# A change to a kernel

A Trainium2 kernel in raw Bass. Each change is traced through the code before it is run; then its result is given, and at the end why.

## The inputs

From the reference program:

~~~python
D_MODEL = 1024
BATCH = 1
SEQ = 1024
DEPTH = 1
DEC_BATCH = 8
DEC_SEQ = 8
PAST_LEN = 4096
PAGE_SIZE = 128
GLA_HEADS = 4
GLA_DV = D_MODEL // (2 * GLA_HEADS)
GLA_DK = GLA_DV // 2
GLA_GATE_RANK = 16
GLA_GATE_NORMALIZER = 16.0
GLA_CHUNK = 64
DIFF_HEADS = 4
DIFF_DV = D_MODEL // (2 * DIFF_HEADS)
DIFF_DH = DIFF_DV // 2
ROPE_THETA = 10000.0
Q_BLOCK = 128
_FF_RAW = -(-8 * D_MODEL // 3)
D_FF = -(-_FF_RAW // 256) * 256
PLE_DIM = 256
EPS = 1e-6
GLA_WIDTH = GLA_HEADS * GLA_DV
DIFF_WIDTH = DIFF_HEADS * DIFF_DV
MIX_WIDTH = GLA_WIDTH + DIFF_WIDTH
IN_SIZES = (GLA_HEADS * GLA_DK, GLA_HEADS * GLA_DK, GLA_WIDTH, GLA_WIDTH, GLA_GATE_RANK,
            DIFF_HEADS * 2 * DIFF_DH, DIFF_HEADS * 2 * DIFF_DH, DIFF_WIDTH)
IN_WIDTH = sum(IN_SIZES)
kernel_name = 'hybrid_gla_diffattn_step'
F32 = jnp.float32
_drawn_inputs = setup_inputs
def setup_inputs(seed: int = 0) -> dict:
    key = jax.random.key(seed)
    ks = iter(jax.random.split(key, 40))
    n_pages = PAST_LEN // PAGE_SIZE
    n_pool = (DEC_BATCH * n_pages * 5) // 4
    def nrm(shape, scale):
        return jax.random.normal(next(ks), shape, F32) * scale
    def gain(shape):
        return 1.0 + 0.05 * jax.random.normal(next(ks), shape, F32)
    perm = jax.random.permutation(next(ks), n_pool)
    page_table = perm[:DEC_BATCH * n_pages].reshape(DEC_BATCH, n_pages).astype(jnp.int32)
    return {
        'x_prompt': nrm((BATCH, SEQ, D_MODEL), 1.0),
        'x_sample': nrm((DEC_BATCH, DEC_SEQ, D_MODEL), 1.0),
        'p_prompt': nrm((DEPTH, BATCH, SEQ, PLE_DIM), 1.0),
        'p_sample': nrm((DEPTH, DEC_BATCH, DEC_SEQ, PLE_DIM), 1.0),
        'cache_k': nrm((DEPTH, n_pool, PAGE_SIZE, DIFF_HEADS, 2, DIFF_DH), 1.0),
        'cache_v': nrm((DEPTH, n_pool, PAGE_SIZE, DIFF_HEADS, DIFF_DV), 1.0),
        'state_gla': nrm((DEPTH, DEC_BATCH, GLA_HEADS, GLA_DK, GLA_DV), 1.0),
        'page_table': page_table,
        'attn_norm_g': gain((DEPTH, D_MODEL)),
        'w_in': nrm((DEPTH, D_MODEL, IN_WIDTH), D_MODEL ** -0.5),
        'w_gk2': nrm((DEPTH, GLA_GATE_RANK, GLA_HEADS * GLA_DK), GLA_GATE_RANK ** -0.5),
        'b_gk': nrm((DEPTH, GLA_HEADS * GLA_DK), 0.1),
        'q_norm_g': gain((DEPTH, DIFF_DH)),
        'k_norm_g': gain((DEPTH, DIFF_DH)),
        'lam_params': nrm((DEPTH, 4, DIFF_DH), 0.1),
        'gla_norm_g': gain((DEPTH, GLA_DV)),
        'diff_norm_g': gain((DEPTH, DIFF_DV)),
        'w_out': nrm((DEPTH, MIX_WIDTH, D_MODEL), MIX_WIDTH ** -0.5),
        'ffn_norm_g': gain((DEPTH, D_MODEL)),
        'w_ffn_gate': nrm((DEPTH, D_MODEL, D_FF), D_MODEL ** -0.5),
        'w_ffn_up': nrm((DEPTH, D_MODEL, D_FF), D_MODEL ** -0.5),
        'w_ffn_down': nrm((DEPTH, D_FF, D_MODEL), D_FF ** -0.5),
        'ple_norm_g': gain((DEPTH, D_MODEL)),
        'w_ple_gate': nrm((DEPTH, D_MODEL, D_MODEL), D_MODEL ** -0.5),
        'w_ple_proj': nrm((DEPTH, PLE_DIM, D_MODEL), PLE_DIM ** -0.5),
    }
def setup_inputs(seed=0):
    import zlib
    import numpy as np
    out = dict(_drawn_inputs(seed))
    spreads = {}
    factors = {'gla_norm_g': 3.152, 'ple_norm_g': 24.559, 'q_norm_g': 3.163, 'diff_norm_g': 3.203}
    for name, (base, spread) in spreads.items():
        noise = np.random.default_rng([zlib.crc32(name.encode()), seed]).standard_normal(out[name].shape)
        drawn = base * np.exp(spread * noise) if base else spread * noise
        out[name] = __import__('jax').numpy.asarray(drawn.astype(out[name].dtype))
    for name, factor in factors.items():
        out[name] = (out[name] * factor).astype(out[name].dtype)
    return out
~~~

## The kernel

This version passes the check below. Parts that the changes do not touch are left out, as marked.

~~~python
import math
from contextlib import ExitStack
import numpy as np
import concourse.bass as bass
from concourse import mybir
F32 = mybir.dt.float32
F32R = mybir.dt.float32r
I32 = mybir.dt.int32
ALU = mybir.AluOpType
ACT = mybir.ActivationFunctionType
AX = mybir.AxisListType
P = 128
D = 1024
NP = 1024
DB, DS = 8, 8
NS = DB * DS
# ... lines 17 to 26 left out
POOL = DB * NPG * 5 // 4
EPS = 1e-6
CHUNKS = [(0, 512), (512, 512), (NP, NS)]
TT = NP // P + 1
# ... lines 31 to 37 left out
for _name, _n in (("ident", P), ("tri", P), ("neg", 3 * P), ("pair", P), ("ones", P), ("past", 120), ("seq", NS),
                  ("row_seq", DB), ("merge", 32), ("sub0", 1), ("sub1", 1)):
# ... lines 40 to 481 left out
def gla_memory(m):
# ... lines 483 to 498 left out
    m.qblk, o = m.at("gla_qblk", o, [P, H, DB, NS])
# ... lines 500 to 504 left out
    m.s0, o = m.at("gla_s0", o, [P, 2, DB, DV])
    m.dec, o = m.at("gla_dec", o, [P, 2, 16])
    m.blk, o = m.at("gla_blk", o, [P, DB, NS])
    m.vblk, o = m.at("gla_vblk", o, [NS, 2, DB, DV])
# ... lines 509 to 514 left out
def gla(nc, io, m, ps, scr, sems):
# ... lines 516 to 537 left out
    with nc.Block() as block:
# ... lines 539 to 567 left out
        def _(gp):
# ... lines 569 to 575 left out
            for b in range(DB):
# ... lines 577 to 599 left out
        def _(act):
# ... lines 601 to 620 left out
            for pr in range(2):
# ... lines 622 to 625 left out
                act.activation(m.dec[:, pr, 8:8 + DB], m.b[:, pr, NP + DS - 1:NP + NS:DS], ACT.Exp
# ... lines 627 to 664 left out
        def _(pe):
# ... lines 666 to 732 left out
            for h in range(H):
                out = o_bank(0)[0:NS, h * DV:h * DV + DV]
                pe.matmul(out, m.atms[:, h, :], m.gvs[:, h * DV:h * DV + DV], start=True, stop=False)
                for b in range(DB):
                    ins = pe.matmul(out, m.qblk[:, h, b, :], m.s0[:, h // 2, b, :], start=False, stop=b == DB - 1)
# ... lines 738 to 758 left out
        def _(dve):
# ... lines 760 to 771 left out
            for pr in range(2):
# ... lines 773 to 786 left out
                dve.tensor_tensor(m.dq[:, pr, NP:NP + NS].rearrange("p (c n) -> p c n", n=DS), v,
                                  v[:, :, DS // 2 - 1:DS // 2].broadcast_to([P, DB, DS]), ALU.subtract
# ... lines 789 to 827 left out
            for pr in range(2):
                v = m.b[:, pr, NP:NP + NS].rearrange("p (c n) -> p c n", n=DS)
                dve.tensor_tensor(m.t2[:, pr, 0:NS].rearrange("p (c n) -> p c n", n=DS),
                                  v[:, :, DS - 1:DS].broadcast_to([P, DB, DS]), v, ALU.subtract
# ... lines 832 to 847 left out
            dve.wait_ge(s["blk_set"], 1 + DB)
            for h in range(H):
                r = slice(DK * (h % 2), DK * (h % 2) + DK)
                pr = h // 2
                dve.tensor_tensor(m.qblk[r, h], m.blk[r], m.t1[r, pr:pr + 1, 2 * NS:3 * NS].broadcast_to([DK, DB, NS]),
# ... lines 853 to 858 left out
                                  ).then_inc(s["s_masked"], 1)
            dve.wait_ge(s["v_loaded"], 32)
            def spread_v(h):
                dve.tensor_tensor(m.vblk[:, h % 2], m.gvs[:, h * DV:h * DV + DV].unsqueeze(1).broadcast_to([NS, DB, DV]),
                                  const(m, "row_seq")[0:NS].unsqueeze(2).broadcast_to([NS, DB, DV]), ALU.mult
                                  ).then_inc(s["s_vblk"], 1)
            spread_v(0)
            spread_v(1)
            dve.wait_ge(s["og_psq"], 1)
            dve.tensor_reduce(m.og_ss[:, 0:TT - 1, :].rearrange("p j h -> p (j h)"),
                              squares(0).rearrange("p (g v) -> p g v", v=DV), AX.X, ALU.add).then_inc(s["og_ss"], 1)
            dve.wait_ge(s["s_o"], 1)
            for pr in range(2):
                dve.tensor_tensor(m.s0[:, pr], m.s0[:, pr],
                                  m.dec[:, pr, 8:8 + DB].unsqueeze(2).broadcast_to([P, DB, DV]), ALU.mult
                                  ).then_inc(s["s_scaled"], 1)
            dve.wait_ge(s["s_scaled"], 2)
            for h in range(H):
                r = slice(DK * (h % 2), DK * (h % 2) + DK)
                pr = h // 2
                dve.wait_ge(s["s_state"], h + 1)
                dve.tensor_tensor(m.s0[r, pr], m.s0[r, pr],
                                  dense[1][r, 0:2, :].rearrange("p a (b v) -> p (a b) v", v=DV), ALU.add
                                  ).then_inc(s["s_added"], 1)
                if h + 2 < H:
                    spread_v(h + 2)
            dve.wait_ge(s["s_ocopied"], 1)
            last = m.og[0:NS, TT - 1, :]
            dve.tensor_tensor(squares(1), last, last, ALU.mult).then_inc(s["og_sq"], 1)
            dve.wait_ge(s["og_sq"], 1)
            dve.tensor_reduce(m.og_ss[0:NS, TT - 1, :], squares(1).rearrange("p (g v) -> p g v", v=DV), AX.X, ALU.add
                              ).then_inc(s["og_ss"], 1)
            dve.wait_ge(s["og_rstd"], 2)
            v = last.rearrange("p (h v) -> p h v", v=DV)
            dve.tensor_tensor(v, v, m.og_ss[0:NS, TT - 1, :].unsqueeze(2).broadcast_to([NS, H, DV]), ALU.mult
                              ).then_inc(s["og_normed"], 1)
            dve.wait_ge(s["gate_done"], 1)
            for j in range(TT):
                w = tokens_of(j)
                dve.wait_ge(s["o_turned"], j + 1)
                v = m.g[:, gate_of:gate_of + H, j * P:j * P + w]
                dve.tensor_tensor(v, v, misc[j % 2].rearrange("p (h t) -> p h t", t=P)[:, :, 0:w], ALU.mult
                                  ).then_inc(s["o_gated"], 1)
def attention_memory(m):
    o = O_RAW
    m.ap, o = m.at("att_p", o, [P, 2, 2, NP])
    m.wt, o = m.at("att_wt", o, [P, NP])
    ak1, o = m.at("att_k1", o, [P, 2, NP // 2])
    m.pts, o = m.at("dec_pt", o, [P, 2, 4, P])
    m.pg, o = m.at("dec_p", o, [P, 2, 4 * PAGE])
    assert o == O_RB, o
    m.av, o = m.at("att_v", o, [P, TT - 1, H * DV])
    m.vs, o = m.at("dec_new_v", o, [P, H * DV])
    ak0, o = m.at("att_k0", o, [P, 2, NP // 2])
    m.aq, o = m.at("att_q", o, [P, QR, 2, P])
    m.ak = (ak0, ak1)
    m.kr, o = m.at("dec_k", o, [P, KR, 4, H * P])
    m.vr, o = m.at("dec_v", o, [P, VR, 4, H * P])
    m.kts, o = m.at("dec_new_k", o, [P, H, NS])
    m.qs, o = m.at("dec_q", o, [P, H, NS])
    m.ptn, o = m.at("dec_ptn", o, [P, P])
    m.sc, o = m.at("att_small", o, [P, 80])
    m.osc, o = m.at("dec_osc", o, [P, DV])
    m.lamp, o = m.at("lam_prod", o, [P, 2, DK])
    assert o <= O_U + 4 * TB, o
    o = O_U + 8 * TB + 32
    m.ss, o = m.at("dec_s", o, [P, PAST + NS])
    m.kt, o = m.at("dec_kt", o, [P, 2, H, 4 * PAGE])
    m.os, o = m.at("dec_os", o, [32, DB, DV])
    m.lam, o = m.at("lam", o, [P, 4, DK])
    o = O_U + KT * TB + 32 + 38400
    m.a_o, o = m.at("att_o", o, [P, TT, H * DV])
    m.mg = m.small[:, 64:64 + KT]
    m.a_ss, o = m.at("att_o_ss", o, [P, TT, H])
    m.qb, o = m.at("dec_qb", o, [P, 2, H, 32])
    m.pn, o = m.at("dec_pn", o, [P, P])
    m.junk, o = m.at("att_o_sq", o, [P, DV])
    m.table, o = m.at("page_ids", o, [1, DB * NPG], I32)
    assert o <= END, o
KR, VR, QR, PRE = 4, 4, 4, 3
# ... lines 939 to 944 stand in the diff
HALVES = 2 * NU + 3
def blocks_of(n):
    return UNITS[n][1] + 1
def pieces_of(n):
    return 1 if blocks_of(n) <= 4 else 2
def pieces_before(n):
    return sum(pieces_of(k) for k in range(n))
class Ring:
    SLOTS = 3
    def __init__(self):
        self.index, self.emptied, self.owners = {}, {}, []
        count = {"act": 0, "dve": 0}
        def use(key, owner):
            self.index[key] = len(self.owners)
            count[owner] += 1
            self.emptied[key] = count[owner]
            self.owners.append((owner, count[owner]))
        for t in range(STEPS):
            if t < NKV:
                for h in range(H):
                    use(("keys", t, h), "act" if h < 3 else "dve")
            b, last = divmod(t - LAG - NG, NG)
            if last == 0 and 0 <= b < DB:
                use(("merge", b), "act")
            v = t - LAG
            if 0 <= v < NKV:
# ... lines 971 to 977 stand in the diff
        return self.index[key] % self.SLOTS
    def filled(self, key):
        return self.index[key] + 1
    def before(self, key):
        r = self.index[key] - self.SLOTS
        return self.owners[r] if r >= 0 else None
def load_pages(eng, m, cache, ring, slot, sem, n):
    for p in range(4):
        page = eng.value_load(m.table[0:1, 4 * n + p:4 * n + p + 1], min_val=0, max_val=POOL - 1)
        eng.dma_start(ring[:, slot, p:p + 1, :], cache[bass.ds(page, 1)].rearrange("o t f -> t o f")).then_inc(sem, 16)
def load_keys(eng, m, scr, h, part, sem):
    c, r = divmod(part, 2)
    eng.dma_start(m.ak[h % 2][DK * r:DK * r + DK, c, :], scr["kT"][h, r, DK * c:DK * c + DK, :]).then_inc(sem, 16)
def load_queries(eng, m, scr, n, sem):
    h, i = UNITS[n]
    for r in range(2):
        eng.dma_start(m.aq[DK * r:DK * r + DK, n % QR], scr["qT"][h, i]).then_inc(sem, 16)
def attention(nc, io, m, ps, scr, sems):
    names = ("lam_in lam_step scored mask_done max_done neg_max exp_done rcp_done w_done turned wt_copied o_done o_copied "
             "ln_done rstd_done normed")
    s = {n: sems("p3_" + n) for n in names.split()}
    names = ("new_in new_v_in zero_done qb_ready ring_filled ring_act ring_dve s_full s_taken mx negm exp_done "
             "expn_done pv_done final scale_set")
    d = {n: sems("p4_" + n) for n in names.split()}
    k_in = [sems(f"p3_k_in{h}") for h in range(H)]
    q_in = [sems(f"p3_q_in{r}") for r in range(QR)]
    k_page_in = [sems(f"p4_k_in{r}") for r in range(KR)]
    v_page_in = [sems(f"p4_v_in{r}") for r in range(VR)]
    w_out_in = [sems(f"p5_w_in{u}") for u in range(2)]
    os_stored = sems("p4_os_stored")
    w_out_scaled, gain_set = sems("p5_w_scaled"), sems("p5_gain_set")
    ident = const(m, "ident")
    ring = Ring()
    bank = lambda n: ps["all"][:, n, :]
    ring_bank = lambda key: bank(2 + ring.slot(key))
    W_BANK, S_BANK, O_BANK = bank(5), bank(6), bank(7)
    score_banks = ps["all"][:, 0:2, :]
    SC = DK ** -0.5
    mx_p, neg_p, sums, rcp = (m.sc[:, 4 * k:4 * k + 4].rearrange("p (u c) -> p u c", u=2) for k in range(4))
    neg_lam = m.sc[:, 20:21]
    mx, esum, ssum, cs, negm = (m.sc[:, 24:33], m.sc[:, 34:52].rearrange("p (u g) -> p u g", u=2), m.sc[:, 52:54],
                                m.sc[:, 54:56], m.sc[:, 56:58])
    def shown(i):
        return i // 2 + 1
    def score_view(i):
        return score_banks[:, :, 0:shown(i) * P]
    def diagonal(i):
        a = (shown(i) - 1) * P
        return score_banks[:, :, a:a + P]
    def mask(i):
        a, _ = CONST_COLS["neg"]
        a += P if i % 2 == 0 else 0
        return m.consts[:, a:a + 2 * P].rearrange("p (b n) -> p b n", b=2)
    with nc.Block() as block:
        @block.sync
        def _(sp):
            sp.dma_start(m.qs[:, :, :], scr["qS"].rearrange("h p t -> p h t")).then_inc(d["new_in"], 16)
            sp.dma_start(m.kts[:, :, :], scr["kS"].rearrange("h p t -> p h t")).then_inc(d["new_in"], 16)
            sp.dma_start(m.lam[:, :, :], io["lam_params"].broadcast_to([P, 4, DK])).then_inc(s["lam_in"], 16)
            for n in range(PRE, KR):
                load_pages(sp, m, io["cache_k"], m.kr, n, k_page_in[n], n)
            sp.dma_start(m.vs[0:NS, :], io["new_v_sample"]).then_inc(d["new_v_in"], 16)
            first_of = {1: KR, 2: KR + 17, 3: KR + 33}
            for n in range(KR, NKV):
                sp.wait_ge(d["ring_filled"], ring.filled(("keys", n - KR, H - 1)))
                load_pages(sp, m, io["cache_k"], m.kr, n % KR, k_page_in[n % KR], n)
                for h, first in first_of.items():
                    if first <= n < first + 4:
                        if h >= 2 and n == first:
                            sp.wait_ge(s["scored"], 2 * 8 * (h - 1))
                        load_keys(sp, m, scr, h, n - first, k_in[h])
                unit = n // 2 + 1
                if n % 2 == 0 and QR <= unit < NU:
                    sp.wait_ge(s["scored"], 2 * (unit - QR) + 2)
                    load_queries(sp, m, scr, unit, q_in[unit % QR])
            sp.wait_ge(s["o_done"], NU)
            for u in range(2):
                sp.dma_start(m.raw[:, u], io["w_out"].rearrange("o (k p) n -> p (o k) n", p=P)[:, :, u * P:u * P + P]
                             ).then_inc(w_out_in[u], 16)
            sp.wait_ge(d["ring_act"], ring.emptied["merge", DB - 1])
# ... lines 1058 to 1074 left out
        def _(act):
# ... lines 1076 to 1078 left out
            def prompt_exps(k):
                if not 0 <= k < 2 * NU:
                    return
                n, c = divmod(k, 2)
# ... lines 1083 to 1107 left out
            def exps(v):
                b, g = divmod(v, NG)
# ... lines 1110 to 1118 left out
                if g == 0:
                    if b:
                        act.wait_ge(d["ring_filled"], ring.filled(("new_p", b - 1)))
                    act.activation(m.pn[:, 0:NS], m.ss[:, PAST:PAST + NS], ACT.Exp, scale=SC,
                                   bias=negm[:, b % 2:b % 2 + 1], accum_out=esum[:, b % 2, NG:NG + 1]
# ... lines 1124 to 1127 left out
            for t in range(STEPS):
                v = t - LAG
                n, c = divmod(t, 2)
                first_group = 0 <= v < NKV and v % NG == 0
# ... lines 1132 to 1147 left out
                if t >= LAG + NG and (t - LAG - NG) % NG == 0:
                    copy_os((t - LAG - NG) // NG)
# ... lines 1150 to 1157 left out
        def _(pe):
            def prompt_scores(k):
                if k >= 2 * NU:
                    return
                n, c = divmod(k, 2)
                (h, i), u = UNITS[n], UNITS[n][0] % 2
                if n % 8 == 0 and c == 0 and h:
                    pe.wait_ge(k_in[h], 64)
                if c == 0 and n >= QR:
                    pe.wait_ge(q_in[n % QR], 32 * (n // QR))
                if k:
                    pe.wait_ge(s["exp_done"], k)
                for r in range(2):
                    rows = slice(DK * r, DK * r + DK)
                    ins = pe.matmul(score_banks[:, r, 0:shown(i) * P], m.aq[rows, n % QR, c, :],
                                    m.ak[u][rows, c, 0:shown(i) * P], start=True, stop=True)
                ins.then_inc(s["scored"], 1)
# ... lines 1175 to 1200 left out
                key = ("keys", t, h)
                emptied(key)
                for p in range(4):
                    ins = pe.transpose(ring_bank(key)[:, p * P:p * P + P], m.kr[:, t % KR, p, h * P:h * P + P], ident)
                ins.then_inc(d["ring_filled"], 1)
            def score(k):
                b, g = divmod(k, NG)
                pe.wait_ge(d["ring_act"], ring.emptied["keys", k, 2])
                pe.wait_ge(d["ring_dve"], ring.emptied["keys", k, 3])
                if g == 0:
                    pe.wait_ge(d["qb_ready"], 2 * b + 2)
                if k:
                    pe.wait_ge(d["s_taken"], k)
                for h in range(H):
                    ins = pe.matmul(S_BANK[32 * h:32 * h + 32, :], m.qb[:, b % 2, h, :], m.kt[:, k % 2, h, :],
                                    start=True, stop=True, tile_position=(0, 32 * h))
                ins.then_inc(d["s_full"], 1)
            def score_new(b):
                if b == 0:
                    pe.wait_ge(d["new_in"], 32)
                key = ("new_s", b)
                emptied(key)
                for h in range(H):
                    ins = pe.matmul(ring_bank(key)[32 * h:32 * h + 32, 0:NS], m.qb[:, b % 2, h, :], m.kts[:, h, :],
                                    start=True, stop=True, tile_position=(0, 32 * h))
                ins.then_inc(d["ring_filled"], 1)
            def turn_new_p(b):
                pe.wait_ge(d["expn_done"], b + 1)
                emptied(("new_p", b))
                pe.transpose(ring_bank(("new_p", b))[:, 0:P], m.pn[:, :], ident).then_inc(d["ring_filled"], 1)
            def turn_p(v):
                pe.wait_ge(d["exp_done"], v + 1)
                emptied(("p", v))
                for p in range(4):
                    ins = pe.transpose(ring_bank(("p", v))[:, p * P:p * P + P], m.pg[:, v % 2, p * P:p * P + P], ident)
                ins.then_inc(d["ring_filled"], 1)
            def values(v):
                b, g = divmod(v, NG)
                if g == 0:
                    pe.wait_ge(d["ring_dve"], ring.emptied["new_p", b])
                    if b == 0:
                        pe.wait_ge(d["new_v_in"], 16)
                    else:
                        pe.wait_ge(d["final"], 4 * b)
                    for h in range(H):
                        pe.matmul(O_BANK[32 * h:32 * h + 32, 0:DV], m.ptn[:, 32 * h:32 * h + 32],
                                  m.vs[:, h * DV:h * DV + DV], start=True, stop=False, tile_position=(0, 32 * h),
                                  skip_group_check=True)
                pe.wait_ge(d["ring_dve"], ring.emptied["p", v])
                pe.wait_ge(v_page_in[v % VR], 64 * (v // VR + 1))
                for p in range(4):
                    for h in range(H):
                        ins = pe.matmul(O_BANK[32 * h:32 * h + 32, 0:DV], m.pts[:, v % 2, p, 32 * h:32 * h + 32],
                                        m.vr[:, v % VR, p, h * P:h * P + P], start=False, stop=g == NG - 1 and p == 3,
                                        tile_position=(0, 32 * h), skip_group_check=True)
                ins.then_inc(d["pv_done"], 1)
            def merge(b):
                pe.wait_ge(d["final"], 4 * b + 4)
                emptied(("merge", b))
                pe.matmul(ring_bank(("merge", b))[0:32, 0:DV], const(m, "merge"), m.osc[:, :], start=True, stop=True
                          ).then_inc(d["ring_filled"], 1)
            pe.wait_ge(d["zero_done"], 4)
            for t in range(STEPS):
                v = t - LAG
                n, c = divmod(t, 2)
                if t < NKV:
                    turn_keys(t, 0)
                    turn_keys(t, 1)
                if c == 0 and 0 <= n - 2 < NU:
                    prompt_out(n - 2)
                if c == 1 and 0 <= n - 1 < NU:
                    prompt_turn(n - 1, 0)
                if t < NKV:
                    turn_keys(t, 2)
                    turn_keys(t, 3)
                if t >= LAG + NG and (t - LAG - NG) % NG == 0:
                    merge((t - LAG - NG) // NG)
                if 0 <= v < NKV:
                    if v % NG == 0:
                        turn_new_p(v // NG)
# ... lines 1281 to 1291 stand in the diff
        def _(dve):
            dve.tensor_copy(m.mg[:, 0:4], gain(m, "mix")[:, 0:4]).then_inc(gain_set, 1)
            dve.tensor_scalar(m.mg[:, 4:8], gain(m, "mix")[:, 4:8], 1.0 - LAM_INIT, None, ALU.mult
                              ).then_inc(gain_set, 1)
            dve.memset(m.qb[:], 0.0).then_inc(d["zero_done"], 1)
            dve.memset(m.pn[:, NS:P], 0.0).then_inc(d["zero_done"], 1)
            dve.memset(m.vs[NS:P, :], 0.0).then_inc(d["zero_done"], 1)
            dve.memset(m.sc[:, 58:60], 0.0).then_inc(d["zero_done"], 1)
            dve.wait_ge(s["lam_in"], 16)
            dve.tensor_tensor(m.lamp[:, :, :], m.lam[:, 0:4:2, :], m.lam[:, 1:4:2, :], ALU.mult
                              ).then_inc(s["lam_step"], 1)
            dve.wait_ge(s["lam_step"], 1)
            dve.tensor_reduce(m.sc[:, 16:18], m.lamp[:, :, :], AX.X, ALU.add).then_inc(s["lam_step"], 1)
            dve.wait_ge(s["lam_step"], 3)
            dve.scalar_tensor_tensor(neg_lam, m.sc[:, 19:20], -LAM_INIT, m.sc[:, 18:19], ALU.add, ALU.subtract
                                     ).then_inc(s["lam_step"], 1)
            dve.wait_ge(s["lam_step"], 4)
            dve.scalar_tensor_tensor(cs[:, 0:1], const(m, "sub1"), neg_lam, const(m, "sub0"), ALU.mult, ALU.add
                                     ).then_inc(d["scale_set"], 1)
            def prompt_maxima(k):
                if k >= 2 * NU:
                    return
                n, c = divmod(k, 2)
                i, u = UNITS[n][1], n % 2
                dve.wait_ge(s["scored"], k + 1)
                dve.tensor_tensor(diagonal(i), diagonal(i), mask(i), ALU.add).then_inc(s["mask_done"], 1)
                dve.wait_ge(s["mask_done"], k + 1)
                dve.tensor_reduce(mx_p[:, u, c:c + 1], score_view(i), AX.XY, ALU.max).then_inc(s["max_done"], 1)
                dve.wait_ge(s["max_done"], k + 1)
                dve.tensor_scalar(neg_p[:, u, c:c + 1], mx_p[:, u, c:c + 1], -SC, None, ALU.mult).then_inc(s["neg_max"], 1)
            def prompt_combine(n):
                i, u = UNITS[n][1], n % 2
                w = (i + 1) * P
                dve.wait_ge(s["exp_done"], 2 * n + 2)
                if n >= 2:
                    dve.wait_ge(s["o_copied"], n - 1)
                dve.reciprocal(rcp[:, u, :], sums[:, u, :]).then_inc(s["rcp_done"], 1)
                dve.wait_ge(s["rcp_done"], 2 * n + 1)
                dve.scalar_tensor_tensor(rcp[:, u, 1:2], rcp[:, u, 1:2], neg_lam, sums[:, u, 0:1], ALU.mult, ALU.mult
                                         ).then_inc(s["rcp_done"], 1)
                dve.wait_ge(s["rcp_done"], 2 * n + 2)
                dve.scalar_tensor_tensor(m.ap[:, u, 0, 0:w], m.ap[:, u, 1, 0:w], rcp[:, u, 1:2], m.ap[:, u, 0, 0:w],
                                         ALU.mult, ALU.add).then_inc(s["w_done"], 1)
            def norm_prompt(h):
                dve.wait_ge(s["rstd_done"], 1)
                v = m.a_o[:, 0:TT - 1, h * DV:h * DV + DV]
                dve.tensor_tensor(v, v, m.a_ss[:, 0:TT - 1, h:h + 1].broadcast_to([P, TT - 1, DV]), ALU.mult
                                  ).then_inc(s["normed"], 1)
            def queries(b):
                if b >= 2:
                    dve.wait_ge(d["ring_filled"], ring.filled(("new_s", b - 2)))
                for c in range(2):
                    r = slice(DK * c, DK * c + DK)
                    dve.tensor_copy(m.qb[r, b % 2, :, DS * c:DS * c + DS], m.qs[r, :, b * DS:b * DS + DS]
                                    ).then_inc(d["qb_ready"], 1)
            def take_keys(t, h):
                dve.wait_ge(d["ring_filled"], ring.filled(("keys", t, h)))
                if t >= 2:
                    dve.wait_ge(d["s_full"], t - 1)
                dve.tensor_copy(m.kt[:, t % 2, h, :], ring_bank(("keys", t, h))).then_inc(d["ring_dve"], 1)
            def max_scores(k):
                b, g = divmod(k, NG)
                dve.wait_ge(d["s_full"], k + 1)
                dve.tensor_reduce(mx[:, g:g + 1], S_BANK, AX.X, ALU.max)
            def copy_scores(k):
                b, g = divmod(k, NG)
                if b:
                    dve.wait_ge(d["exp_done"], k - NG + 1)
                dve.tensor_copy(m.ss[:, 512 * g:512 * g + 512], S_BANK).then_inc(d["s_taken"], 1)
            def take_new(b):
                key = ("new_s", b)
                dve.wait_ge(d["ring_filled"], ring.filled(key))
                dst = m.ss[:, PAST:PAST + NS]
                if b:
                    dve.wait_ge(d["expn_done"], b)
                a = CONST_COLS["past"][0] + 56 - b * DS
# ... lines 1368 to 1373 stand in the diff
                dve.tensor_scalar(negm[:, b % 2:b % 2 + 1], ssum[:, 1:2], -SC, None, ALU.mult).then_inc(d["negm"], 1)
            def take_new_p(b):
                dve.wait_ge(d["ring_filled"], ring.filled(("new_p", b)))
                if b:
                    dve.wait_ge(d["pv_done"], NG * (b - 1) + 1)
                dve.tensor_copy(m.ptn[:, :], ring_bank(("new_p", b))[:, 0:P]).then_inc(d["ring_dve"], 1)
            def take_p(v):
                dve.wait_ge(d["ring_filled"], ring.filled(("p", v)))
                if v >= 2:
                    dve.wait_ge(d["pv_done"], v - 1)
                dve.tensor_copy(m.pts[:, v % 2].rearrange("p a b -> p (a b)"), ring_bank(("p", v))).then_inc(d["ring_dve"], 1)
            def final_scale(b):
                dve.wait_ge(d["exp_done"], NG * b + NG)
                dve.wait_ge(d["expn_done"], b + 1)
                dve.tensor_reduce(ssum[:, 0:1], esum[:, b % 2, :], AX.X, ALU.add).then_inc(d["final"], 1)
                dve.wait_ge(d["final"], b * 4 + 1)
                dve.reciprocal(ssum[:, 0:1], ssum[:, 0:1]).then_inc(d["final"], 1)
                dve.wait_ge(d["final"], b * 4 + 2)
                dve.tensor_tensor(cs[:, 1:2], ssum[:, 0:1], cs[:, 0:1], ALU.mult).then_inc(d["final"], 1)
            def finalize(b):
                dve.wait_ge(d["final"], b * 4 + 3)
                dve.wait_ge(d["pv_done"], NG * b + NG)
                if b:
                    dve.wait_ge(d["ring_filled"], ring.filled(("merge", b - 1)))
                dve.tensor_scalar(m.osc[:, :], O_BANK[:, 0:DV], cs[:, 1:2], None, ALU.mult).then_inc(d["final"], 1)
            dve.wait_ge(d["zero_done"], 4)
            dve.wait_ge(d["scale_set"], 1)
            dve.wait_ge(d["new_in"], 32)
            queries(0)
            for t in range(STEPS):
                v = t - LAG
                n, c = divmod(t, 2)
                if t >= LAG + NG and (t - LAG - NG) % NG == 0:
                    finalize((t - LAG - NG) // NG)
# ... lines 1408 to 1416 stand in the diff
                    if v % NG == 0:
                        take_new_p(v // NG)
                    take_p(v)
                if c == 0 and 0 <= n - 1 < NU:
                    prompt_combine(n - 1)
                prompt_maxima(t)
                if t % NG == 4 and t // NG + 1 < DB:
                    queries(t // NG + 1)
                if t >= LAG + NG - 1 and (t - LAG - NG + 1) % NG == 0:
                    final_scale((t - LAG - NG + 1) // NG)
                if HALVES < t <= HALVES + H:
                    norm_prompt(t - HALVES - 1)
def dense_memory(m):
    m.h, o = m.at("h", O_U, [P, KT, T])
    second = O_U + KT * TB + 32
    m.xr, o = m.at("x_again", second, [P, TT, D])
    assert o <= second + 38400, o
    m.osqs, _ = m.at("sample_o_sq", O_U, [P, H * DV])
    m.hhi, o = m.at("h_hi", second, [P, KT, T], F32R)
    m.hlo, _ = m.at("h_lo", O_XL, [P, KT, T], F32R)
    m.tg, o = m.at("t_gate", o, [P, 2, T])
    m.tu, o = m.at("t_up", o, [P, 2, T])
    assert o <= END, o
    both, o = m.at("rstd_and_sum", O_RB, [P, 2, T])
    m.rb, m.acc = both[:, 0], both[:, 1]
    assert o <= O_XH, o
    m.zhi, o = m.at("hidden_hi", O_XH, [P, 2, 2, T], F32R)
    m.zlo, o = m.at("hidden_lo", o, [P, 2, 2, T], F32R)
    assert o <= O_XL, o
    m.phi, o = m.at("p_hi", O_XH, [P, 2, T], F32R)
    m.plo, o = m.at("p_lo", o, [P, 2, T], F32R)
    m.pwhi, o = m.at("w_proj_hi", o, [P, 2, KT, P], F32R)
    m.pwlo, o = m.at("w_proj_lo", o, [P, 2, KT, P], F32R)
    assert o <= O_XL, o
    o = second + KT * TB + 32
    three, o = m.at("ple_gate_and_y", o, [P, 3, T])
    m.gt, m.gp = three[:, 0], three[:, 1:3]
    m.p_in, _ = m.at("p_in", o, [P, TT, PLE])
    m.ys, o = m.at("y_stage", o, [P, 2, TT, P])
    assert o <= END, o
def h_hi(act, m, s, n):
    if n >= 2:
        act.wait_ge(s["h_sum"], n - 1)
    act.activation(m.tg[:, n % 2], m.h[:, n], ACT.Square).then_inc(s["h_sq"], 1)
    act.activation(m.hhi[:, n], m.h[:, n], ACT.Copy).then_inc(s["h_hi"], 1)
def h_sum(eng, m, s, n):
    eng.wait_ge(s["h_sq"], n + 1)
    if n == 0:
        eng.tensor_copy(m.acc, m.tg[:, 0]).then_inc(s["h_sum"], 1)
    else:
        eng.wait_ge(s["h_sum"], n)
        eng.tensor_tensor(m.acc, m.acc, m.tg[:, n % 2], ALU.add).then_inc(s["h_sum"], 1)
def h_lo(dve, m, s, n):
    dve.tensor_tensor(m.hlo[:, n], m.h[:, n], f32(m.hhi[:, n]), ALU.subtract).then_inc(s["h_lo"], 1)
def rstd_pe(pe, m, ps, s):
    for q in range(3):
        if q == 2:
            pe.wait_ge(s["rb_ln"], 1)
        pe.matmul(ps["misc"][q % 2][:, 0:SPAN], const(m, "ones"), m.acc[:, q * SPAN:q * SPAN + SPAN],
                  start=True, stop=True).then_inc(s["ss_full"], 1)
def rstd_act(act, m, ps, s):
    for q in range(3):
        act.wait_ge(s["ss_full"], q + 1)
        act.activation(m.rb[:, q * SPAN:q * SPAN + SPAN], ps["misc"][q % 2][:, 0:SPAN], ACT.Ln, scale=1.0 / D,
                       bias=m.eps[:, :]).then_inc(s["rb_ln"], 1)
    act.wait_ge(s["rb_ln"], 3)
    act.activation(m.rb, m.rb, ACT.Exp, scale=-0.5).then_inc(s["rb_done"], 1)
def mixer(nc, io, m, ps, scr, sems):
    names = ("w_scaled w_hi w_lo product_done evacuated g_hi g_lo o_sq o_ss o_ln o_rstd o_normed o_turned o_hi "
             "o_lo pad_set x_turned h_hi h_sq h_sum")
    s = {n: sems("p5_" + n) for n in names.split()}
    w_in = [sems(f"p5_w_in{u}") for u in range(2)]
    x_in = [sems(f"p5_x_in{g}") for g in range(3)]
    x_taken = [sems(f"p5_x_taken{u}") for u in range(2)]
    ffn_w_in = [sems(f"p6_w_in{u}") for u in range(2)]
    ffn_w_scaled = sems("p6_w_scaled")
    os_stored, os_in = sems("p4_os_stored"), sems("p5_os_in")
    dense, misc = ps["dense"], ps["misc"]
    ident = const(m, "ident")
    w_dram = io["w_out"].rearrange("o (k p) n -> p (o k) n", p=P)
    groups = [(0, 4), (4, 8), (8, 9)]
    x_steps = [(k, g) for k in range(KT) for g in range(3)]
    last = m.a_o[0:NS, TT - 1, :]
    last_ss = m.a_ss[0:NS, TT - 1, :]
    with nc.Block() as block:
        @block.sync
        def _(sp):
            sp.wait_ge(os_stored, 16 * H)
            sp.dma_start(last, scr["os"]).then_inc(os_in, 16)
# ... lines 1506 to 1620 left out
        def _(dve):
# ... lines 1622 to 1639 left out
            dve.tensor_tensor(m.osqs[0:NS, :], last, last, ALU.mult).then_inc(s["o_sq"], 1)
            dve.wait_ge(s["o_sq"], 1)
            dve.tensor_reduce(last_ss, m.osqs[0:NS, :].rearrange("p (h v) -> p h v", v=DV), AX.X, ALU.add
# ... lines 1643 to 1646 left out
            v = last.rearrange("p (h v) -> p h v", v=DV)
# ... lines 1648 to 2083 left out
def make_tables():
# ... lines 2085 to 2100 left out
    put("row_seq", (s[:, None] // DS == np.arange(DB)[None, :]).astype(np.float32))
# ... lines 2102 to 2106 left out
    pos = np.concatenate([np.arange(NP), PAST + np.tile(np.arange(DS), DB), np.zeros(T - NP - NS)]).astype(np.float32)
# ... lines 2108 to 2134 left out
_OUTS = [("y_prompt", (1, NP, D), (1, NP, D)), ("y_sample", (DB, DS, D), (DB, DS, D)),
         ("new_k_prompt", (NP, H * P), (1, 1, NP, H, 2, DK)), ("new_v_prompt", (NP, H * DV), (1, 1, NP, H, DV)),
         ("new_gla_prompt", (H, DK, DV), (1, 1, H, DK, DV)),
         ("new_k_sample", (NS, H * P), (1, DB, DS, H, 2, DK)), ("new_v_sample", (NS, H * DV), (1, DB, DS, H, DV)),
         ("new_gla_sample", (DB, H, DK, DV), (1, DB, H, DK, DV))]
# ... lines 2140 to 2153 left out
    host.update(cache_k=a["cache_k"].reshape(POOL, PAGE, H * P), cache_v=a["cache_v"].reshape(POOL, PAGE, H * DV),
                gains=gains, consts=consts, cos=cos, sin=sin)
# ... lines 2156 to 2165 left out
~~~

## The check

Each version is built for the chip and then run in the instruction-level simulator with its race detector on. The run must end, and the outputs must be finite and agree with the reference within bounds. A version can fail by a data race, a semaphore race, a deadlock, NaN or inf, wrong values, a read of memory that it has not written, or a refusal by the build. The simulator fills memory that was never written with NaN and refuses most reads of bytes that still belong to an earlier tile. The race detector takes semaphore waits and drains, with what follows from them, as order. Queue order serves between TensorE's matmuls and transposes, except in the row-tile case below; on another engine it does not order a compute instruction's write after an earlier compute instruction's read, whatever the distance. It also counts as data races, when nothing orders them, two engines on one PSUM bank and 32-partition quadrant, reads included; two matmuls from different row tiles of one tiling mode into one bank and quadrant; and two Pool instructions in which different Q7 cores both read or both write the same 16 partitions, the cores being counted from each operand's start partition. A wait on an engine's compute instruction covers its earlier compute instructions. Most reads of SBUF or PSUM bytes last written under another tensor's name are refused, padding included.

## Change 1, to the kernel above

~~~diff
--- before.py
+++ after.py
@@ -939,6 +939,7 @@
 NG = NPG // 4
 NKV = DB * NG
 LAG = NG + 1
+NEW_AT = NG - 2
 STEPS = NKV + LAG + 1
 UNITS = [(h, i) for h in range(H) for i in (0, 7, 1, 6, 2, 5, 3, 4)]
 NU = len(UNITS)
@@ -971,7 +972,7 @@
                 if v % NG == 0:
                     use(("new_p", v // NG), "dve")
                 use(("p", v), "dve")
-            b, last = divmod(t - NG, NG)
+            b, last = divmod(t - NEW_AT, NG)
             if last == 0 and 0 <= b < DB:
                 use(("new_s", b), "dve")
     def slot(self, key):
@@ -1281,11 +1282,11 @@
                     turn_p(v)
                 if c == 1 and 0 <= n - 1 < NU and pieces_of(n - 1) == 2:
                     prompt_turn(n - 1, 1)
-                prompt_scores(t)
                 if 1 <= t <= NKV:
                     score(t - 1)
-                if t and t % NG == 0 and t // NG <= DB:
-                    score_new(t // NG - 1)
+                prompt_scores(t)
+                if t % NG == NEW_AT and t // NG < DB:
+                    score_new(t // NG)
                 if 0 <= v < NKV:
                     values(v)
         @block.vector
@@ -1368,6 +1369,7 @@
                 dve.tensor_tensor(dst, ring_bank(key)[:, 0:NS], m.consts[:, a:a + NS], ALU.add).then_inc(d["ring_dve"], 1)
                 dve.wait_ge(d["ring_dve"], ring.emptied[key])
                 dve.tensor_reduce(mx[:, NG:NG + 1], dst, AX.X, ALU.max).then_inc(d["mx"], 1)
+            def batch_max(b):
                 dve.wait_ge(d["mx"], b * 2 + 1)
                 dve.tensor_reduce(ssum[:, 1:2], mx, AX.X, ALU.max).then_inc(d["mx"], 1)
                 dve.wait_ge(d["mx"], b * 2 + 2)
@@ -1408,9 +1410,11 @@
                 if 0 <= t - 2 < NKV:
                     max_scores(t - 2)
                 if 0 < t - 1 <= NKV and (t - 1) % NG == 0:
-                    take_new((t - 1) // NG - 1)
+                    batch_max((t - 1) // NG - 1)
                 if 0 <= t - 2 < NKV:
                     copy_scores(t - 2)
+                if (t - 1) % NG == NEW_AT and (t - 1) // NG < DB:
+                    take_new((t - 1) // NG)
                 if t < NKV:
                     take_keys(t, 3)
                 if 0 <= v < NKV:
~~~

### Trace

1. Hunks in order.
   - `NEW_AT = NG - 2` is added.
   - `Ring` books `("new_s", b)` at `t - NEW_AT` instead of `t - NG`.
   - PE issues `score(t-1)` before `prompt_scores(t)` and `score_new(b)` at t = 8b+6. This touches S_BANK, ring banks 2 to 4, qb, `s_full` and `ring_filled`.
   - `take_new` is split: the `dst` add and the reduce into `mx[:, NG]` stay, and `batch_max(b)` takes the reduce over `mx` and `negm`.
   - DVE calls `batch_max` where `take_new` stood, and `take_new` after `copy_scores`.

2. Numbers: 4096/128 = 32 pages gives NG = 8, NKV = 64, LAG = 9, NEW_AT = 6, STEPS = 74. `new_s` was booked at t = 8, 16, ..., 64 and is now at 6, 14, ..., 62.

3. Do ring bookings match issue order? Booking at one t is keys 0..3, merge, new_p, p, new_s. PE issues `turn_keys` 0..3, merge, `turn_new_p`, `turn_p`, then `score_new`, which agrees. The DVE owner order at t = 6 is keys(6,3), then new_s(0). DVE takes keys(6,3) in iteration 6 and new_s(0) in iteration 7, before `take_keys(7, 3)`. For b = 1, p(5) is taken in iteration 14 and new_s(1) in 15. The last is b = 7, booked at 62 and taken at 63. At t = 0, (-1) % 8 = 7, so no call is made. The `ring_dve` counts hold.

4. Can the new position deadlock? In iteration 7, keys(7,2) on PE reuses the slot of new_s(0), three bookings back. DVE reaches `take_new(0)` after `max_scores(5)` and `copy_scores(5)`, which need `s_full` 6, from PE iteration 6. For b = 1, `take_new` in DVE iteration 15 waits `expn_done` 1. `values(0)` at PE t = 9 already depends on that exp through new_p(0), so the increment does not depend on later work. `score(t-1)` needs `s_taken` t-1 from `copy_scores(t-2)`, whose `s_full` came one PE iteration earlier. No cycle appears. ACT's loop calls are partly left out.

5. Is qb safe? `queries(b)` waits for new_s(b-2), which no longer follows the last score of batch b-2. For b = 2, new_s(0) fills at PE t = 6 while `score(7)` reads `qb[:, 0]` at t = 8. `queries(2)` runs in DVE iteration 12, after `max_scores(10)` has waited `s_full` 11, and that wait covers `score(7)`. On the reading side, `score_new(b)` follows `score(8b)` at t = 8b+1, which waited `qb_ready` 2b+2.

6. Is `mx[:, 8]` rewritten while still read? `batch_max(0)` reads it in iteration 9, then waits `mx` 2. `take_new(1)` writes it in iteration 15, after that wait. The counts run 1 (iteration 7), 2 (iteration 9), 3 (iteration 15), matching the waits `b * 2 + 1` and `b * 2 + 2`.

7. What orders `mx[:, 0:8]` before the reduce over all of `mx`? `max_scores` is `dve.tensor_reduce(mx[:, g:g + 1], S_BANK, AX.X, ALU.max)` with no increment, so only a wait on a later DVE instruction or an explicit drain can cover it. Formerly iteration 9 ran `max_scores(7)`, the `dst` add, `wait_ge(d["ring_dve"], ring.emptied[key])`, the `mx[:, 8]` reduce and the wait on `mx` 1. Both increments came from instructions behind `max_scores(7)`, so they covered column 7.

8. Now DVE iteration 9 runs `max_scores(7)`, writing `mx[:, 7:8]`, then `batch_max(0)`: `dve.wait_ge(d["mx"], 1)` followed by `dve.tensor_reduce(ssum[:, 1:2], mx, ...)`. The value 1 was reached by `take_new(0)` in iteration 7, ahead of `max_scores(7)`. `s_full` 8 inside `max_scores` concerns PE and precedes the write. `copy_scores(7)`, whose `s_taken` would follow, is issued after `batch_max`. Nothing between the two reduces waits on DVE completion of `max_scores(7)`.

9. Does adjacency on one queue serve? The Trainium skill's VectorE page says the DRAIN does not make a same-engine read-after-write safe, and reports a just-written statistic read stale without a semaphore. The detector takes semaphore waits and drains as order, and neither is present. The access recurs for each batch, at t = 9, 17, ..., 65.

10. Remaining places: swapping `score` and `prompt_scores` changes no bank, since S_BANK is bank 6 and `score_banks` are 0 and 1, each with its own waits. `dst` in `m.ss` is rewritten only behind `expn_done` b. Its later ACT read waits for `negm`, which follows the `mx` wait for that batch.

11. Weighing: ring order, counts, qb reuse and progress close. The read of `mx[:, 7]` by `batch_max` directly after its unsignalled write is unordered on every schedule, first at DVE iteration 9. The forecast is a data race on `mx` in SBUF; a stale maximum might still give nearly right softmax values, but the race detector should stop first.

Verdict before the run: it fails with a data race (chance of passing: 5 in 100).

### Result

The version failed with a data race.

~~~text
RaceCondition: Single-core race (core 0)
READ(att_small_109) without proper synchronization with prior op WRITE(att_small_109) which is DVE instruction #402, but this READ is only synchronized with DVE instructions through #400.
Prior Instruction I-16498 : DVE TensorReduce wait:S[p4_s_full]>=8 out=[dt.float32@att_small_109_set+31:[[80, 128], [1, 1]]] in=[dt.float32@psum_set+3072:[[4096, 128], [1, 512]]] op=AluOpType.max axis=AxisListType.X 
Current Instruction I-16500 : DVE TensorReduce wait:S[p4_mx]>=1 out=[dt.float32@att_small_109_set+53:[[80, 128], [1, 1]]] in=[dt.float32@att_small_109_set+24:[[80, 128], [1, 9]]] op=AluOpType.max axis=AxisListType.X  update:S[p4_mx]++1
~~~

## Trying a fix

Step 8 found this. WRITE #402 is `max_scores(7)`, with its own wait `p4_s_full` >= 8, into column 31, which is `mx[:, 7]`. The READ is `batch_max(0)` over columns 24 to 32; its `p4_mx` >= 1 covers DVE only through #400.

~~~diff
--- before.py
+++ after.py
@@ -1371,4 +1371,5 @@
                 dve.tensor_reduce(mx[:, NG:NG + 1], dst, AX.X, ALU.max).then_inc(d["mx"], 1)
             def batch_max(b):
+                dve.wait_ge(d["s_taken"], NG * b + NG)
                 dve.wait_ge(d["mx"], b * 2 + 1)
                 dve.tensor_reduce(ssum[:, 1:2], mx, AX.X, ALU.max).then_inc(d["mx"], 1)
@@ -1410,8 +1411,8 @@
                 if 0 <= t - 2 < NKV:
                     max_scores(t - 2)
+                if 0 <= t - 2 < NKV:
+                    copy_scores(t - 2)
                 if 0 < t - 1 <= NKV and (t - 1) % NG == 0:
                     batch_max((t - 1) // NG - 1)
-                if 0 <= t - 2 < NKV:
-                    copy_scores(t - 2)
                 if (t - 1) % NG == NEW_AT and (t - 1) // NG < DB:
                     take_new((t - 1) // NG)
~~~

At t = 8b+9, `copy_scores(8b+7)` follows the last maximum and raises `s_taken` to 8b+8, exactly the new wait, so all of `mx` is covered. No semaphore count changes. `negm` now follows a copy that may wait for the previous batch's last exp, which of the `negm` counts needs only the earlier `negm`, so no cycle is expected. The left-out ACT lines and a race hidden behind the first remain the main risk. Chance of passing: 88 in 100.

The patched version passed the check.

The run confirms that `s_taken` at `NG * b + NG` orders all of `mx` before `batch_max(b)` in the simulator; the patched version was not run on a chip. The try is wrong that `p4_mx` >= 1 covers DVE through #400: that count comes from `take_new(0)` in iteration 7. By the printed issue order, #400 is the score reduce of `prompt_maxima(8)`, which the `max_done` wait in iteration 8 had already covered; #401 is the scaling behind it. The patch cures the fault and keeps the earlier `new_s`, the split of `take_new` and the `score` swap. It gives up issuing `batch_max` before the last score copy of its batch, and so before that copy's `exp_done` wait. That the last exp "needs only the earlier `negm`" leaned on left-out ACT lines. The wait and the move were not tested apart.

## Why change 1 failed

Only waits and drains order two VectorE accesses in the check. Before the change, `take_new` ran after `max_scores(7)`, and its `ring_dve` and `mx` increments, with the waits on them, covered that earlier write. The Trainium skill's VectorE page says that the DRAIN does not make a same-engine read-after-write safe, and reports stale reads on trn2, so a chip is exposed as well. How far a stale maximum would move the outputs is not run.

The trace in hindsight. The forecast of a data race on `mx` was right. Steps 7 and 8 decided it: they named the column, the iteration and the wait value, and both hold. Recounted, the bookings at 6, 14, ..., 62, the slot reuse by keys(7,2), the `qb` reuse at iteration 12 and the recurrence at 9, 17, ..., 65 hold too.

The patched version leaves the moved `new_s` bookings, the `score` swap and the `qb` reuse as they were, and it passes, so the doubts closed in steps 3 to 6 and 10 are settled for the simulator. Step 4 noted that ACT's loop calls are partly left out; the pass shows no deadlock there. Step 11's remark that softmax values might stay nearly right is a guess, not run.

To carry over. When a reduction on VectorE is split and its signalling half is moved earlier, list every column that the remaining reduce reads and check that some wait ahead of that reduce takes, directly or through another engine's wait, a count raised by a VectorE compute instruction at or after the last write of each, or that a drain stands between. An unsignalled write may have been covered only by the increments that moved.
